# A change to a kernel

A Trainium2 kernel in raw Bass. Each change is traced through the code before it is run; then its result is given, and at the end why.

## The inputs

From the reference program:

~~~python
D_MODEL = 1024
BATCH = 1
SEQ = 256
DEPTH = 1
RWKV_HEADS = 8
RWKV_HEAD_DIM = 64
RWKV_WIDTH = RWKV_HEADS * RWKV_HEAD_DIM
DECAY_LORA = 64
ICLR_LORA = 64
GATE_LORA = 128
ATTN_HEADS = 8
ATTN_HEAD_DIM = 64
ATTN_WIDTH = ATTN_HEADS * ATTN_HEAD_DIM
MOBA_BLOCK = 256
MOBA_TOP_K = 3
Q_CHUNK = 128
POOL_WINDOWS = (2, 4, 8, 16)
POOL_GROUPS = 4
POOL_GROUP_DIM = 128
POOL_WIDTH = POOL_GROUPS * POOL_GROUP_DIM
N_BRANCH = 3
D_FF = 4 * D_MODEL
RMS_EPS = 1e-6
GN_EPS = 64e-5
NEG_INF = -1e30
RWKV_IN = 3 * RWKV_WIDTH + DECAY_LORA + ICLR_LORA + GATE_LORA
ATTN_IN = 3 * ATTN_WIDTH
GATE_IN = N_BRANCH * D_MODEL
N_IN = RWKV_IN + ATTN_IN + POOL_WIDTH + GATE_IN
kernel_name = 'hybrid_rwkv7_moba_pool_gated_block'
_drawn_inputs = setup_inputs
def setup_inputs(seed: int = 0) -> dict:
    key = jax.random.key(seed)
    ks = jax.random.split(key, 24)
    L, D, W = DEPTH, D_MODEL, RWKV_WIDTH
    nrm = lambda k, s: jax.random.normal(k, s, jnp.float32)
    return {
        'x': nrm(ks[0], (BATCH, SEQ, D)),
        'norm1_g': 1.0 + 0.05 * nrm(ks[1], (L, D)),
        'w_in': nrm(ks[2], (L, D, N_IN)) * D ** -0.5,
        'shift_mu': jax.random.uniform(ks[3], (L, RWKV_IN), jnp.float32),
        'w0': jax.random.uniform(ks[4], (L, W), jnp.float32, minval=-6.0, maxval=-1.0),
        'w_up': nrm(ks[5], (L, DECAY_LORA, W)) * 0.5 * DECAY_LORA ** -0.5,
        'a0': 0.5 * nrm(ks[6], (L, W)),
        'a_up': nrm(ks[7], (L, ICLR_LORA, W)) * 0.5 * ICLR_LORA ** -0.5,
        'g_up': nrm(ks[8], (L, GATE_LORA, W)) * GATE_LORA ** -0.5,
        'k_k': 0.85 + 0.05 * nrm(ks[9], (L, W)),
        'k_a': 1.0 + 0.05 * nrm(ks[10], (L, W)),
        'r_k': 0.1 * nrm(ks[11], (L, RWKV_HEADS, RWKV_HEAD_DIM)),
        'lnx_g': 1.0 + 0.05 * nrm(ks[12], (L, W)),
        'lnx_b': 0.01 * nrm(ks[13], (L, W)),
        'qn_g': 1.0 + 0.05 * nrm(ks[14], (L, ATTN_HEAD_DIM)),
        'kn_g': 1.0 + 0.05 * nrm(ks[15], (L, ATTN_HEAD_DIM)),
        'pool_w': nrm(ks[16], (L, POOL_GROUPS, POOL_GROUP_DIM, POOL_GROUP_DIM)) * POOL_GROUP_DIM ** -0.5,
        'pool_scale': 1.0 + 0.1 * nrm(ks[17], (L, POOL_WIDTH)),
        'w_branch': nrm(ks[18], (L, N_BRANCH, W, D)) * W ** -0.5,
        'w_out': nrm(ks[19], (L, D, D)) * D ** -0.5,
        'norm2_g': 1.0 + 0.05 * nrm(ks[20], (L, D)),
        'w_ff1': nrm(ks[21], (L, D, D_FF)) * D ** -0.5,
        'w_ff2': nrm(ks[22], (L, D_FF, D)) * D_FF ** -0.5,
    }
def setup_inputs(seed=0):
    import zlib
    import numpy as np
    out = dict(_drawn_inputs(seed))
    spreads = {}
    factors = {'w_up': 8.0,
     'k_k': 17.884,
     'k_a': 3.54,
     'lnx_g': 4.091,
     'lnx_b': 30.041,
     'qn_g': 8.0,
     'kn_g': 8.0}
    for name, (base, spread) in spreads.items():
        noise = np.random.default_rng([zlib.crc32(name.encode()), seed]).standard_normal(out[name].shape)
        drawn = base * np.exp(spread * noise) if base else spread * noise
        out[name] = __import__('jax').numpy.asarray(drawn.astype(out[name].dtype))
    for name, factor in factors.items():
        out[name] = (out[name] * factor).astype(out[name].dtype)
    return out
~~~

## The kernel

This version passes the check below. Parts that the changes do not touch are left out, as marked.

~~~python
from contextlib import ExitStack
import numpy as np
import concourse.bass as bass
from concourse import mybir
F32 = mybir.dt.float32
F32R = mybir.dt.float32r
ALU = mybir.AluOpType
ACT = mybir.ActivationFunctionType
AX_X = mybir.AxisListType.X
P = 128
T, D = 256, 1024
TT = T // P
KD = D // P
HEADS, HD = 8, 64
W = HEADS * HD
PAIRS = HEADS // 2
N_RWKV, N_ATTN, N_POOL = 3 * W + 256, 3 * W, W
D_FF = 4 * D
RMS_EPS, GN_EPS = 1e-6, 64e-5
WINDOWS = (2, 4, 8, 16)
PAD = 16
LEVELS = 5
SLOPES = [2.0 ** (-8.0 * (h + 1) / HEADS) for h in range(HEADS)]
C_ID, C_BLK, C_CUM, C_BIAS = 0, 128, 256, 386
C_SI = C_BIAS + 384
C_LEV = C_SI + 128
C_M1T = C_LEV + LEVELS * HD
C_NEG = C_M1T + HD
C_INV = C_NEG + 256
C_ALL = C_INV + 4 * 16
V_MU, V_A0, V_KK, V_KA, V_RK, V_LG, V_LB, V_PS, V_G1, V_G2, V_QN, V_KN = 0, 14, 18, 22, 26, 30, 34, 38, 42, 50, 58, 59
V_ALL = 60
UNITS = [("feat", c) for c in (3 * W, W, W + 256, 0, 256, 2 * W, 2 * W + 256)]
UNITS += [("tok", N_RWKV + c, kh) for c in (2 * W, 0, W) for kh in range(2)]
UNITS += [("feat", N_RWKV + N_ATTN + c) for c in (0, 256)]
GATES_AT = N_RWKV + N_ATTN + N_POOL
# ... lines 37 to 43 left out
SLOTS = len(UNITS)
PIECES = 2 * SLOTS
STAGES = 3
RING = 6
FIRST_AHEAD = 3
WARM = 4
AHEAD = 5
S_VA, S_QK, S_POOL, S_GATE, S_BR, S_OUT = 7, 9, 13, 15, 27, 33
S_FF = 37
PROD_AT = {(8, 0): (0, 0), (8, 2): (0, 1), (9, 0): (1, 0), (9, 2): (1, 1)}
FIRST_XT_AT = {(8, 3): 0, (9, 3): 1}
FIRST_X_AT = {(9, 1): 0, (10, 1): 1}
BK_AT = {(9, 3): 0, (10, 3): 1}
S_LEV = 11
STEPS = 4
STEP_AT = {(15 + 2 * n, 1): (n, "U") for n in range(STEPS)}
STEP_AT.update({(16 + 2 * n, p + (n == 0)): (n, work) for n in range(STEPS) for p, work in ((0, "sa"), (2, "o"))})
MEAN_AT = {(19, 3): 0, (23, 2): 1}
SQUARE_AT = {(20, 1): 0, (23, 3): 1}
VAR_AT = {(20, 3): 0, (24, 1): 1}
ROOT_AT = {(21, 3): 0, (25, 1): 1}
S_GN = (22, 25)
S_HEAD = 15
FEAT_BANK = {0: 0, 1: 1, 2: 2, 3: 3, 4: 0, 5: 1, 6: 0, 13: 1, 14: 0}
S_TURN = (12, 14)
S_PY = 25
V_POOL_W = 2 * (S_HEAD + 2 * PAIRS) + 8
def split_places(n):
    def lead(n):
        return n + min(AHEAD, FIRST_AHEAD + n // 4)
    return range(lead(n - 1) + 1 if n else FIRST_AHEAD, min(lead(n) + 1, PIECES))
def level_place(t):
    return t - S_LEV if S_LEV <= t < S_LEV + LEVELS else None
def step_place(t, p):
    return STEP_AT.get((t, p), (None, None))
def pair_place(t, p):
    g, late = (t - S_HEAD) // 2, (t - S_HEAD) % 2
    if p == 1 and not late and 0 <= g <= PAIRS:
        return g
    return g if p == 3 and late and 0 <= g < PAIRS else None
def plan_turns():
    turn, count, signalled, ring = {}, [0] * 8, [0] * 8, [4, 5, 6, 7]
    def use(name, bank=None, dense=False):
        if bank is None:
            bank = ring[0]
            ring.append(ring.pop(0))
        turn[name] = (bank, count[bank], signalled[bank])
        count[bank] += 1
        signalled[bank] += not dense
    for i in range(4):
        use(("x", i))
    for t, u in enumerate(UNITS):
# ... lines 96 to 99 left out
        for p in range(4):
            if p == 0:
# ... lines 102 to 113 left out
                    use(("unit", t, 0), b)
                    use(("unit", t, 1), b + 1, dense=True)
                elif u[0] == "out" and u[1] == 0:
                    for tt in range(TT):
                        use(("out", u[2], tt), 2 * u[2] + tt, dense=tt == 1)
                elif u[0] == "ff1":
                    use(("ff", u[1]), dense=True)
                elif u == ("ff2", 0):
                    for b in range(4):
                        use(("mlp", b // 2, b % 2), b)
            for n in pe_uses(t, p):
                use(*n)
    return turn
def turned_place(t, p):
    return {(S_OUT - 1, 1): (0, 0), (S_OUT - 1, 2): (0, 1), (S_OUT, 1): (1, 0), (S_OUT, 3): (1, 1)}.get((t, p))
def h2_place(t, p):
    return {(S_FF - 1, 1): 0, (S_FF, 0): 1}.get((t, p))
def pe_uses(t, p):
# ... lines 132 to 140 left out
        return [(("kb", 0),), (("kb", 1),)]
    if (t, p) == (4, 3):
        return [(("g", 0),), (("g", 1),)]
    if (t, p) == (7, 3):
        return [(("vt", c),) for c in range(TT)]
    out = []
    if (t, p) == (8, 1):
        out += [(("bonus", 0),), (("bonus", 1),)]
    if t in S_TURN and p == 1:
        out += [(("qb", S_TURN.index(t), tt),) for tt in range(TT)]
    if (t, p) in PROD_AT:
        out += [(("prod", *PROD_AT[t, p], e),) for e in range(2)]
    if (t, p) in FIRST_X_AT:
        out += [(("X0", FIRST_X_AT[t, p]),)]
    if (t, p) in BK_AT:
        out += [(("bk", BK_AT[t, p], s),) for s in range(2 - BK_AT[t, p])]
    l = level_place(t)
    if l is not None:
# ... lines 159 to 182 left out
            out += [(("score", g, e),) for e in range(2)]
    if t == S_PY and p in (0, 2):
        out += [(("pool", p // 2),)]
    if turned_place(t, p):
        out += [(("mt", *turned_place(t, p)),)]
    if h2_place(t, p) is not None:
        out += [(("h2", 2 * h2_place(t, p) + i),) for i in range(2)]
    return out
def dense_ends():
    ends = {}
    for t, u in enumerate(UNITS):
        if u[0] == "feat":
            ends[("unit", t)] = 2 * t + 2
        for tt in range(TT):
            if u[0] == "branch" and tt == 1:
                ends[("unit", t, 1)] = 2 * t + 2
        if u[0] == "tok" and u[2] == 1:
            ends[("tok", u[1], 1)] = 2 * t + 2
        if u[0] == "out" and u[1] == 1:
            ends[("out", u[2], 1)] = 2 * t + 2
        if u[0] == "ff1":
            ends[("ff", u[1])] = 2 * t + 2
    return ends
DENSE_END = dense_ends()
def build_layer(nc: bass.Bass, x, w_in, w_up, w0, a_up, g_up, pool_w, w_branch, w_out, w_ff1, w_ff2, vecs, consts, out):
    turn = plan_turns()
    ctx = ExitStack()
    with ctx:
        def sb(name, shape, dt=F32):
            return ctx.enter_context(nc.sbuf_tensor(name, shape, dt))
        def sem(name):
            return ctx.enter_context(nc.semaphore(name))
        stage = sb("stage", [P, STAGES, 1024])
        w_hi = sb("w_hi", [P, RING, 1024], F32R)
        w_lo = sb("w_lo", [P, RING, 1024], F32R)
        h_hi = sb("h_hi", [P, KD, T], F32R)
        h_lo = sb("h_lo", [P, KD, T], F32R)
        y_hi = sb("y_hi", [P, KD, T], F32R)
        y_lo = sb("y_lo", [P, KD, T], F32R)
        r_hi = sb("r_hi", [P, 4, T], F32R)
        r_lo = sb("r_lo", [P, 4, T], F32R)
        xs = sb("xs", [P, TT, D])
        cst = sb("cst", [P, C_ALL])
# ... lines 226 to 275 left out
        ffs, fsq = ([flat[:, 512 * i + o:512 * i + o + 512] for i in range(2)] for o in (0, 1024))
        omu, oka, gq8 = small[:, 0:14], small[:, 14:18], small[:, 18:19]
        ss1, rs1, ss2, r2 = (small[:, 20 + 2 * i:22 + 2 * i] for i in range(4))
# ... lines 279 to 286 left out
        def col(i):
            return vec[:, i:i + 1]
        def by_channel(ap):
            return ap.unsqueeze(3).to_broadcast([P, ap.shape[1], ap.shape[2], HD])
        def wide(ap, n):
            return ap.unsqueeze(1).to_broadcast([ap.shape[0], n, ap.shape[1]])
        banks = [ctx.enter_context(nc.psum_tensor(f"bank{i}", [P, 512], F32)) for i in range(8)]
        full = [sem(f"full{i}") for i in range(8)]
        drained = [sem(f"drained{i}") for i in range(8)]
        def ps(name):
            return banks[turn[name][0]]
        def full_of(name):
            return full[turn[name][0]]
        def drained_of(name):
            return drained[turn[name][0]]
        def room(eng, name):
            b, before, _ = turn[name]
            if before:
                eng.wait_ge(drained[b], before)
            return banks[b]
        def take(eng, name):
            b, _, before = turn[name]
            if name in DENSE_END:
                eng.wait_ge(used, DENSE_END[name])
            else:
                eng.wait_ge(full[b], before + 1)
            return banks[b]
        def copied(eng, name):
            b, before, _ = turn[name]
            eng.wait_ge(drained[b], before + 1)
        x_in = [sem(f"x_in{tt}") for tt in range(TT)]
        id_in, vec_in, cst_in, mask_in, small_in, w0_in, g_in, pool_in = (
            sem(n) for n in ("id_in", "vec_in", "cst_in", "mask_in", "small_in", "w0_in", "g_in", "pool_in"))
        loaded = [sem(f"loaded{i}") for i in range(STAGES)]
        hi_done, lo_done = sem("hi_done"), sem("lo_done")
        used = sem("used")
# ... lines 323 to 338 left out
                             "yr_ready"))
        neg_ready, exps_ready, p_ready = sem("neg_ready"), sem("exps_ready"), sem("p_ready")
        ya_hi = sem("ya_hi")
        pad_ready, pool_step, pd_ready, yp_hi = (sem(n) for n in ("pad_ready", "pool_step", "pd_ready", "yp_hi"))
        m_pre, m_hi = (sem(n) for n in ("m_pre", "m_hi"))
        ss2_ready, h2_hi = sem("ss2_ready"), sem("h2_hi")
        f_hi, f_ready = sem("f_hi"), sem("f_ready")
        fin_ready, stored = sem("fin_ready"), sem("stored")
        block = ctx.enter_context(nc.Block())
        def piece_view(buf, v, slots=RING):
            kind = UNITS[v // 2][0]
            k = {"feat": 4, "ff1": 4, "ff2": 1}.get(kind, 2)
            return buf[:, v % slots].rearrange("p (k n) -> p k n", k=k)
# ... lines 352 to 366 left out
        def mix_tile(t, j):
            return UNITS[t][1] // P + j
        def mix_dst(t, j):
            m = mix_tile(t, j)
            return (rmix, kmix, vmix, lmix)[m // 4][:, m % 4]
        @block.sync
        def _(sp):
            for tt in range(TT):
                sp.dma_start(xs[:, tt], x[0, P * tt:P * tt + P, :]).then_inc(x_in[tt], 16)
            sp.dma_start(cst[:, C_ID:C_ID + P], consts[:, C_ID:C_ID + P]).then_inc(id_in, 16)
            for v in range(PIECES):
                if v >= STAGES:
                    sp.wait_ge(lo_done, v - STAGES + 1)
                sp.dma_start(piece_view(stage, v, STAGES), piece_dram(v)).then_inc(loaded[v % STAGES], 16)
                if v == 0:
                    sp.dma_start(vec[:], vecs).then_inc(vec_in, 16)
                if v == 14:
                    sp.dma_start(cst[:, C_BIAS:C_ALL], consts[:, C_BIAS:C_ALL]).then_inc(mask_in, 16)
                if v == 5:
                    sp.dma_start(lora[0:64, 0], w_up[0]).then_inc(small_in, 16)
                    sp.dma_start(lora[64:128, 1], a_up[0]).then_inc(small_in, 16)
                    sp.dma_start(w0_wide, w0[0].partition_broadcast(P)).then_inc(w0_in, 16)
                    sp.dma_start(cst[:, P:C_BIAS], consts[:, P:C_BIAS]).then_inc(cst_in, 16)
                if v == 8:
                    sp.dma_start(lora[:, 2], g_up[0]).then_inc(g_in, 16)
                if v == V_POOL_W:
                    last = ("pv", PAIRS - 1)
                    sp.wait_ge(full_of(last), turn[last][2] + 1)
                    sp.dma_start(pool_sb, pool_w[0].rearrange("g c d -> c g d")).then_inc(pool_in, 16)
            for n in range(4):
                sp.wait_ge(fin_ready, n + 1)
                tt, c = n // 2, n % 2
                sp.dma_start(out[0, P * tt:P * tt + P, 512 * c:512 * c + 512],
                             xs[:, tt, 512 * c:512 * c + 512]).then_inc(stored, 16)
            sp.wait_ge(stored, 64)
        @block.tensor
        def _(pe):
            def mm3(o, lh, ll, rh, rl, first, last):
                pe.matmul(o, lh, rh, start=first, stop=False)
                pe.matmul(o, lh, rl, start=False, stop=False)
                return pe.matmul(o, ll, rh, start=False, stop=last)
            def first_unit():
                o = room(pe, ("unit", 0))
                for half in range(2):
# ... lines 411 to 431 left out
                    if half == 1:
                        pe.wait_ge(lo_done, 2)
                        for k in range(4):
                            for j in range(2):
                                ins = pe.matmul(outs[j], wl[:, k, cols[j]], h_hi[:, 4 + k], start=False, stop=(k, j) == (3, 1))
                    ins.then_inc(used, 1)
            def part(t, p):
                u, v = UNITS[t], 2 * t + p // 2
                if p % 2 == 0:
                    pe.wait_ge(lo_done, v + 1)
                wh, wl = piece_view(w_hi, v), piece_view(w_lo, v)
                i = p % 2
                if u[0] in ("feat", "ff1"):
                    name = ("unit", t) if u[0] == "feat" else ("ff", u[1])
                    if p == 0:
                        o = room(pe, name)
                    else:
                        o = ps(name)
                    cols = slice(P * i, P * i + P)
                    for kk in range(4):
                        k = 4 * (p // 2) + kk
                        if k % 2 == 0 and u == ("ff1", 0) and i == 0:
                            copied(pe, ("h2", k // 2))
                        ins = mm3(o[:, T * i:T * i + T], wh[:, kk, cols], wl[:, kk, cols], h_hi[:, k], h_lo[:, k],
                                  (k, i) == (0, 0), (k, i) == (7, 1))
                elif u[0] == "ff2":
                    kt, buf = p // 2, 2 * (u[1] % 2)
                    if p == 0:
                        pe.wait_ge(f_ready, u[1] + 1)
                    for c in range(2):
                        name = ("mlp", i, c)
                        if u[1] == 0 and kt == 0:
                            room(pe, name)
                        ins = mm3(ps(name)[:], r_hi[:, buf + kt, P * i:P * i + P], r_lo[:, buf + kt, P * i:P * i + P],
                                  wh[:, 0, 512 * c:512 * c + 512], wl[:, 0, 512 * c:512 * c + 512],
                                  u[1] == 0 and kt == 0, u == UNITS[-1] and kt == 1)
                        if u == UNITS[-1] and kt == 1 and (i, c) != (1, 1):
                            ins.then_inc(full_of(name), 1)
                elif u[0] == "branch":
                    if p == 0:
                        if u[1] == 1:
                            copied(pe, ("pv", PAIRS - 1))
                        elif u[1] == 2:
# ... lines 475 to 503 left out
                if p % 2:
                    ins.then_inc(used, 1)
            pe.wait_ge(warm_ready, 1)
            for _ in range(WARM):
                pe.matmul(banks[3][:], flat[:, 0:P], flat[:, 0:512], start=True, stop=True)
            pe.wait_ge(id_in, 16)
            for tt in range(TT):
                for i in range(4):
# ... lines 512 to 516 left out
                    if tt == TT - 1:
                        ins.then_inc(full_of(("x", i)), 1)
            def products(c, g):
                if g == 0:
                    pe.wait_ge(ops_ready, 1)
                both = [room(pe, ("prod", c, g, e)) for e in range(2)]
                for i in range(4):
                    j, s = 2 * g + i // 2, i % 2
                    for e, o in enumerate(both):
                        ins = pe.matmul(o[halves[e], P * i:P * i + P], bk[c][halves[e], j, s, 0:HD],
                                        ar[c][halves[e], j, :, HD * s:HD * s + HD], start=True, stop=True)
                    for e, o in enumerate(both):
                        ins = pe.matmul(o[halves[1 - e], P * i:P * i + P], bk[c][halves[e], j, s, HD:P],
                                        ar[c][halves[e], j, :, HD * s:HD * s + HD], start=True, stop=True)
                        if i == 3:
                            ins.then_inc(full_of(("prod", c, g, e)), 1)
            def turn_x(l, c):
                o = room(pe, ("XT", l, c))
                for j in range(PAIRS):
                    ins = pe.transpose(o[:, P * j:P * j + P], x_c[:, c, j].rearrange("p s n -> p (s n)"), ident)
                ins.then_inc(full_of(("XT", l, c)), 1)
            def extra(t, p):
# ... lines 539 to 592 left out
                    copied(pe, ("unit", 6))
                    for c in range(TT):
                        o = room(pe, ("vt", c))
                        for j in range(PAIRS):
                            ins = pe.transpose(o[:, P * j:P * j + P], vmix[:, j, P * c:P * c + P], ident)
                        ins.then_inc(full_of(("vt", c)), 1)
                if (t, p) == (8, 1):
                    pe.wait_ge(rk_ready, 1)
                    for i in range(2):
                        o = room(pe, ("bonus", i))
                        pe.matmul(o[:], blk, att[:, 512 * i:512 * i + 512], start=True, stop=True).then_inc(full_of(("bonus", i)), 1)
                if t in S_TURN and p == 1:
                    n = S_TURN.index(t)
                    for tt in range(TT):
                        copied(pe, ("tok", N_RWKV + W * n, tt))
                        o = room(pe, ("qb", n, tt))
                        for j in range(PAIRS):
                            ins = pe.transpose(o[:, P * j:P * j + P], sq_att[tt][:, P * j:P * j + P], ident)
                        ins.then_inc(full_of(("qb", n, tt)), 1)
                if (t, p) in PROD_AT:
                    products(*PROD_AT[t, p])
                if (t, p) in FIRST_X_AT:
                    c = FIRST_X_AT[t, p]
                    pe.wait_ge(xt_ready, c + 1)
                    o = room(pe, ("X0", c))
                    for j in range(PAIRS):
                        ins = pe.transpose(o[:, P * j:P * j + P], xt_c[c][:, j].rearrange("p e n -> p (e n)"), ident)
# ... lines 620 to 774 left out
                            o = ps(("h2", i)) if tt else room(pe, ("h2", i))
# ... lines 776 to 787 left out
        def _(act):
            def high(v):
                act.wait_ge(loaded[v % STAGES], 16 * (v // STAGES + 1))
                if v >= RING:
                    act.wait_ge(used, v - RING + 1)
                nc.scalar.copy(w_hi[:, v % RING], stage[:, v % STAGES]).then_inc(hi_done, 1)
            for tt in range(TT):
                act.wait_ge(x_in[tt], 16)
                nc.scalar.activation(xn[:, tt], xs[:, tt], ACT.Square, accum_out=ss1[:, tt:tt + 1]).then_inc(ss_ready, 1)
            high(0)
            act.wait_ge(vec_in, 16)
# ... lines 799 to 806 left out
            def extra(t, p):
# ... lines 808 to 828 left out
                if (t, p) == (3, 2):
                    act.wait_ge(kkraw_ready, 1)
                    nc.scalar.activation(ksq, kkn, ACT.Square).then_inc(ksq_ready, 1)
                if (t, p) == (4, 3):
                    act.wait_ge(kk_inv, 1)
                    nc.scalar.copy(kkb.rearrange("p c (h v) -> p c h v", v=HD), by_channel(kk_tok)).then_inc(kkb_ready, 1)
                if t in S_TURN and p == 1:
                    n = S_TURN.index(t)
# ... lines 837 to 858 left out
                if (t, p) in FIRST_X_AT:
                    c = FIRST_X_AT[t, p]
                    o = take(act, ("X0", c))
                    nc.scalar.copy(x_c[:, c].rearrange("p j s n -> p (j s n)"), o[:]).then_inc(drained_of(("X0", c)), 1)
                if (t, p) in BK_AT:
                    c = BK_AT[t, p]
# ... lines 865 to 871 left out
                if l is not None and p == 0 and l > 0:
                    for c in range(TT):
                        o = take(act, ("XT", l - 1, c))
                        nc.scalar.copy(xt_c[c].rearrange("p j e n -> p (j e n)"), o[:]).then_inc(drained_of(("XT", l - 1, c)), 1)
                if l is not None and p == 2:
                    for s in range(2):
# ... lines 878 to 892 left out
                if (t, p) in SQUARE_AT:
                    c = SQUARE_AT[t, p]
                    act.wait_ge(oc_ready, c + 1)
                    nc.scalar.activation(osq, oc[c], ACT.Square).then_inc(osq_ready, 1)
                if t in S_GN and p == 3:
                    c = S_GN.index(t)
# ... lines 899 to 903 left out
                if t - 1 in S_GN and p == 1:
                    c = S_GN.index(t - 1)
                    act.wait_ge(yr_pre, c + 1)
                    nc.scalar.copy(r_hi[:, :, P * c:P * c + P], ytmp).then_inc(yr_hi_done, 1)
                g = pair_place(t, p)
                if g is not None and p == 3:
                    for e in range(2):
                        o = take(act, ("pt", g, e))
                        nc.scalar.copy(prob[e], o[:, 0:384]).then_inc(drained_of(("pt", g, e)), 1)
                if g is not None and p == 1 and g > 0:
                    o = take(act, ("pv", g - 1))
                    nc.scalar.copy(y_hi[:, g - 1], o[:, 0:T]).then_inc(ya_hi, 1)
                if g is not None and p == 1 and g < PAIRS:
                    for e in range(2):
# ... lines 918 to 936 left out
                    for i in (2 * h2_place(t, p), 2 * h2_place(t, p) + 1):
                        o = take(act, ("h2", i))
                        for kk in range(2):
                            k = 2 * i + kk
                            ins = nc.scalar.mul(h_hi[:, k], o[:, T * kk:T * kk + T], col(V_G2 + k))
                        ins.then_inc(h2_hi, 1)
                if (t, p) == (S_FF, 1):
                    for ch in range(2):
                        for tt in range(TT):
                            copied(act, ("out", ch, tt))
                    for tt in range(TT):
                        nc.scalar.activation(big[:, 2 + tt], xs[:, tt], ACT.Square, accum_out=ss2[:, tt:tt + 1])\
                          .then_inc(ss2_ready, 1)
            def finish(t):
# ... lines 951 to 957 left out
                elif t in (S_QK + 1, S_QK + 3):
                    for tt in range(TT):
                        o = take(act, ("tok", u[1], tt))
                        nc.scalar.activation(sq_att[tt], o[:], ACT.Square).then_inc(qk_sq, 1)
                elif S_GATE <= t < S_BR:
                    if u[2] == 1:
# ... lines 964 to 968 left out
                elif t == S_VA + 1:
                    for tt in range(TT):
                        name = ("tok", u[1], tt)
                        o = take(act, name)
                        nc.scalar.copy(vatt[:, tt], o[:]).then_inc(drained_of(name), 1)
                elif t in (S_POOL, S_POOL + 1):
                    i = t - S_POOL
                    act.wait_ge(pad_ready, 1)
                    o = take(act, ("unit", t))
                    nc.scalar.copy(pu[:, 2 * i:2 * i + 2, PAD:PAD + T], o[:].rearrange("p (g t) -> p g t", g=2))\
                      .then_inc(drained_of(("unit", t)), 1)
                elif u[0] == "ff1":
                    i = u[1]
                    if i >= 2:
                        act.wait_ge(f_ready, i - 1)
                    o = take(act, ("ff", i))
                    nc.scalar.activation(ffs[i % 2], o[:], ACT.Relu).then_inc(drained_of(("ff", i)), 1)
                    copied(act, ("ff", i))
                    if i >= 2:
                        act.wait_ge(used, 2 * (UNITS.index(("ff2", i - 2)) + 1))
                    nc.scalar.activation(r_hi[:, 2 * (i % 2):2 * (i % 2) + 2], ffs[i % 2].rearrange("p (k t) -> p k t", k=2),
                                         ACT.Square).then_inc(f_hi, 1)
            for t in range(SLOTS):
                step = (t, 2) in STEP_AT or (t, 3) in STEP_AT
                if t == 3:
                    extra(t, 2)
                if step:
                    extra(t, 0)
# ... lines 997 to 1014 left out
        def _(dve):
            step = [0]
            def link(ins):
                step[0] += 1
                ins.then_inc(own, 1)
                dve.wait_ge(own, step[0])
            def low(v):
                dve.wait_ge(hi_done, v + 1)
                dve.tensor_tensor(w_lo[:, v % RING], stage[:, v % STAGES], w_hi[:, v % RING].bitcast(F32), ALU.subtract)\
                   .then_inc(lo_done, 1)
            def rest(dst, src, high_part):
                return dve.tensor_tensor(dst, src, high_part.bitcast(F32), ALU.subtract)
            dve.memset(flat[:, 0:512], 1.0).then_inc(warm_ready, 1)
# ... lines 1028 to 1050 left out
            def decay_input():
                dve.wait_ge(w0_in, 16)
                for i in range(2):
                    o = take(dve, ("z", i))
                    dve.tensor_tensor(sg[:, i], o[:], w0_wide, ALU.add).then_inc(drained_of(("z", i)), 1)
            def extra(t, p):
                if (t, p) == (3, 0):
# ... lines 1058 to 1101 left out
                    dve.tensor_tensor(e_end, e_up[:, 0, :, 128:129].squeeze(2), e_dn[:, 1, :, 0:1].squeeze(2), ALU.mult)\
                       .then_inc(ops_ready, 1)
                    for j in range(PAIRS):
                        ins = dve.scalar_tensor_tensor(out=q4(att[:])[:, j], in0=rmix[:, j], scalar=col(V_RK + j), in1=k2[:, j],
                                                       op0=ALU.mult, op1=ALU.mult)
                    ins.then_inc(rk_ready, 1)
                if (t, p) == (8, 1):
                    copied(dve, ("unit", 5))
                    copied(dve, ("unit", 6))
                    for i in range(2):
                        o = take(dve, ("bonus", i))
                        dve.tensor_tensor(vmix[:, 2 * i:2 * i + 2], o[:].rearrange("p (j t) -> p j t", j=2),
                                          vmix[:, 2 * i:2 * i + 2], ALU.mult).then_inc(drained_of(("bonus", i)), 1)
                if (t, p) in PROD_AT:
                    c, g = PROD_AT[t, p]
                    if g == 0:
                        dve.wait_ge(mask_in, 16)
                    for e in range(2):
                        name = ("prod", c, g, e)
                        o = take(dve, name)
                        dve.tensor_tensor(gm[c][:, 2 * g:2 * g + 2, :, e].rearrange("p j s n -> p (j s) n"),
                                          o[:].rearrange("p (i n) -> p i n", i=4), wide(cst[:, C_SI:C_SI + P], 4), ALU.mult)\
                           .then_inc(drained_of(name), 1)
                if (t, p) in FIRST_XT_AT:
# ... lines 1126 to 1146 left out
                if t + 1 in S_TURN and p in (0, 3):
                    n = S_TURN.index(t + 1)
                    for tt in range(TT):
                        if p == 0:
                            dve.wait_ge(qk_sq, 2 * n + tt + 1)
                            link(dve.tensor_reduce(qk_tok[tt], by_head(sq_att[tt]), AX_X, ALU.add))
                            dve.tensor_scalar(qk_tok[tt], qk_tok[tt], 1.0 / HD, RMS_EPS, ALU.mult, ALU.add).then_inc(qk_ms, 1)
                        else:
                            dve.wait_ge(qk_inv, 2 * n + tt + 1)
# ... lines 1156 to 1184 left out
                if (t, p) in MEAN_AT:
# ... lines 1186 to 1189 left out
                    link(dve.tensor_scalar(gsum, gsum, -1.0 / HD, None, ALU.mult))
                    dve.tensor_tensor(heads(oc[c]), heads(oc[c]), per_head(gsum), ALU.add).then_inc(oc_ready, 1)
                if (t, p) in VAR_AT:
                    c = VAR_AT[t, p]
                    dve.wait_ge(osq_ready, c + 1)
                    link(dve.tensor_reduce(gvar, heads(osq), AX_X, ALU.add))
                    dve.tensor_scalar(gvar, gvar, 1.0 / HD, GN_EPS, ALU.mult, ALU.add).then_inc(gvar_ready, 1)
                if (t, p) in ROOT_AT:
                    c = ROOT_AT[t, p]
# ... lines 1199 to 1208 left out
                if t - 1 in S_GN and p == 1:
                    c = S_GN.index(t - 1)
                    ts = slice(P * c, P * c + P)
                    dve.wait_ge(yr_hi_done, c + 1)
                    rest(r_lo[:, :, ts], ytmp, r_hi[:, :, ts]).then_inc(yr_ready, 1)
                g = pair_place(t, p)
                if g is not None and p == 1 and g > 0:
                    dve.wait_ge(ya_hi, g)
                    o = take(dve, ("pv", g - 1))
                    rest(y_lo[:, g - 1], o[:, 0:T], y_hi[:, g - 1]).then_inc(drained_of(("pv", g - 1)), 1)
                if g is not None and p == 1 and g < PAIRS:
                    for e in range(2):
# ... lines 1221 to 1226 left out
                        for tt in range(TT):
                            w = prob[e][:, 0:P] if tt == 0 else prob[e][:, P:P + T]
                            m = 2 * e + tt
                            dve.tensor_reduce(nmax[:, m:m + 1], w, AX_X, ALU.max, negate=True).then_inc(neg_ready, 1)
                g = pair_place(t, p - 1)
                if g is not None and p == 2 and g < PAIRS:
# ... lines 1233 to 1255 left out
                if h2_place(t, p) is not None:
                    for i in (2 * h2_place(t, p), 2 * h2_place(t, p) + 1):
                        dve.wait_ge(h2_hi, i + 1)
                        o = take(dve, ("h2", i))
                        for kk in range(2):
                            k = 2 * i + kk
                            ins = dve.scalar_tensor_tensor(out=h_lo[:, k], in0=o[:, T * kk:T * kk + T], scalar=col(V_G2 + k),
                                                           in1=h_hi[:, k].bitcast(F32), op0=ALU.mult, op1=ALU.subtract)
                        ins.then_inc(drained_of(("h2", i)), 1)
                if (t, p) == (S_FF, 3):
                    dve.wait_ge(ss2_ready, 2)
                    link(dve.tensor_scalar(r2, ss2, 1.0 / D, RMS_EPS, ALU.mult, ALU.add))
                    link(dve.reciprocal(r2, r2))
            def finish(t):
                u = UNITS[t]
                if t < S_VA:
                    o = take(dve, ("unit", t))
                    dve.wait_ge(keep_part, 2 * t + 2)
                    for j in range(2):
                        dst, m = mix_dst(t, j), mix_tile(t, j)
                        ins = dve.scalar_tensor_tensor(out=dst[:, 1:T], in0=o[:, T * j:T * j + T - 1], scalar=col(V_MU + m),
                                                       in1=dst[:, 1:T], op0=ALU.mult, op1=ALU.add)
                    ins.then_inc(drained_of(("unit", t)), 1)
                elif u[0] == "branch":
                    n, ch = u[1], u[2]
                    g = 2 * n + ch
                    for tt in range(TT):
                        copied(dve, ("tok", GATES_AT + 512 * g, tt))
                        o = take(dve, ("unit", t, tt))
                        dve.scalar_tensor_tensor(out=gates[g][:, tt], in0=gates[g][:, tt], scalar=1.0, in1=o[:],
                                                 op0=ALU.add, op1=ALU.mult)\
                           .then_inc(drained_of(("unit", t, tt)), 1)
                        if n == 0:
                            copied(dve, ("unit", t, tt))
                            dve.tensor_tensor(gates[ch][:, tt], gates[ch][:, tt], gates[2 + ch][:, tt], ALU.add).then_inc(m_pre, 1)
                        if n == 2:
                            copied(dve, ("unit", t, tt))
                            dve.tensor_tensor(gates[2 + ch][:, tt], gates[2 + ch][:, tt], gates[4 + ch][:, tt], ALU.add)
                elif u[0] == "out" and u[1] == 1:
                    for tt in range(TT):
                        name = ("out", u[2], tt)
                        o = take(dve, name)
                        xc = xs[:, tt, 512 * u[2]:512 * u[2] + 512]
                        dve.tensor_tensor(xc, xc, o[:], ALU.add).then_inc(drained_of(name), 1)
                elif u[0] == "ff1":
                    i = u[1]
                    copied(dve, ("ff", i))
                    link(dve.tensor_tensor(fsq[i % 2], ffs[i % 2], ffs[i % 2], ALU.mult))
                    dve.wait_ge(f_hi, i + 1)
                    b = 2 * (i % 2)
                    rest(r_lo[:, b:b + 2], fsq[i % 2].rearrange("p (k t) -> p k t", k=2), r_hi[:, b:b + 2])\
                        .then_inc(f_ready, 1)
            for t in range(SLOTS):
                if t == 2:
                    decay_input()
                extra(t, 0)
                for v in split_places(2 * t):
                    low(v)
# ... lines 1314 to 1316 left out
                    low(v)
                extra(t, 2)
                finish(t)
                extra(t, 3)
                for v in split_places(2 * t + 1) if late else ():
                    low(v)
            for tt in range(TT):
                for c in range(2):
                    if (tt, c) == (1, 1):
                        dve.wait_ge(used, PIECES)
                        o = ps(("mlp", tt, c))
                    else:
                        o = take(dve, ("mlp", tt, c))
                    xc = xs[:, tt, 512 * c:512 * c + 512]
                    dve.scalar_tensor_tensor(out=xc, in0=o[:], scalar=r2[:, tt:tt + 1], in1=xc, op0=ALU.mult, op1=ALU.add)\
                       .then_inc(fin_ready, 1)
        @block.gpsimd
        def _(pool):
            pool.memset(minus_half, -0.5).then_inc(half_ready, 1)
            pool.memset(vtok[:], 0.0).then_inc(zero_ready, 1)
            pool.memset(s_bd[:], 0.0).then_inc(zero_ready, 1)
            pool.wait_ge(half_ready, 1)
            def inverse_root(ap, done):
                shape = list(ap.shape)
                half = minus_half if len(shape) == 2 else minus_half.unsqueeze(2)
                pool.tensor_tensor(ap, ap, half.to_broadcast(shape), ALU.pow).then_inc(done, 1)
            for tt in range(TT):
                pool.wait_ge(ms_ready, tt + 1)
                inverse_root(rs1[:, tt:tt + 1], rs_ready)
            copied(pool, ("kk",))
            inverse_root(kk_tok, kk_inv)
            def inverse_norm(n):
                for tt in range(TT):
                    pool.wait_ge(qk_ms, 2 * n + tt + 1)
                    inverse_root(qk_tok[tt], qk_inv)
            for n in range(2):
                inverse_norm(n)
            for s in range(2):
                copied(pool, ("bk", 0, s))
            pool.memset(pu[:, :, 0:PAD], 0.0).then_inc(pad_ready, 1)
            pool.memset(pt1[:, 0:PAD], 0.0).then_inc(pad_ready, 1)
            pool.memset(pt2[:, 0:PAD], 0.0).then_inc(pad_ready, 1)
            pool.wait_ge(pad_ready, 3)
            steps = 0
            for g, w in enumerate(WINDOWS):
                copied(pool, ("unit", S_POOL + g // 2))
                src, s = pu[:, g], 1
                while s < w:
                    dst = (pt1, pt2)[s.bit_length() % 2]
                    pool.tensor_tensor(dst[:, PAD:], src[:, PAD:], src[:, PAD - s:PAD + T - s], ALU.add).then_inc(pool_step, 1)
                    steps += 1
                    pool.wait_ge(pool_step, steps)
                    src, s = dst, 2 * s
                pool.tensor_tensor(pd[:, 0:PAD], src[:, PAD:2 * PAD], cst[:, C_INV + PAD * g:C_INV + PAD * g + PAD], ALU.mult)\
                    .then_inc(pool_step, 1)
                pool.tensor_scalar(pd[:, PAD:T], src[:, 2 * PAD:], 1.0 / w, None, ALU.mult).then_inc(pool_step, 1)
                steps += 2
                pool.wait_ge(pool_step, steps)
                pool.tensor_tensor(pu[:, g, PAD:], pd, pu[:, g, PAD:], ALU.subtract).then_inc(pd_ready, 1)
                pool.wait_ge(pd_ready, g + 1)
            def group_norm_root(c):
                pool.wait_ge(gvar_ready, c + 1)
                inverse_root(gvar, groot_ready)
            group_norm_root(0)
            group_norm_root(1)
# ... lines 1382 to 1404 left out
def channel_columns(shift_mu, a0, k_k, k_a, r_k, lnx_g, lnx_b, pool_scale, norm1_g, norm2_g, qn_g, kn_g):
    rows = [a.reshape(-1, P) for a in (shift_mu, a0, k_k, k_a, r_k, lnx_g, lnx_b, pool_scale, norm1_g, norm2_g)]
    rows += [np.concatenate([a, a], axis=1) for a in (qn_g, kn_g)]
    return np.ascontiguousarray(np.concatenate(rows, axis=0).T)
_WEIGHTS = ["x", "w_in", "w_up", "w0", "a_up", "g_up", "pool_w", "w_branch", "w_out", "w_ff1", "w_ff2"]
def kernel(**inputs):
# ... lines 1411 to 1418 left out
    args = [nc.dram_tensor(n, v.shape, mybir.dt.from_np(v.dtype), kind="ExternalInput").ap() for n, v in arrays.items()]
    args.append(nc.dram_tensor("out_0", (1, T, D), F32, kind="ExternalOutput").ap())
# ... lines 1421 to 1424 left out
~~~

## The check

Each version is built for the chip and then run in the instruction-level simulator with its race detector on. The run must end, and the outputs must be finite and agree with the reference within bounds. A version can fail by a data race, a semaphore race, a deadlock, NaN or inf, wrong values, a read of memory that it has not written, or a refusal by the build. The simulator fills memory that was never written with NaN and refuses most reads of bytes that still belong to an earlier tile.

## Change 1, to the kernel above

~~~diff
--- before.py
+++ after.py
@@ -66,6 +66,7 @@
 S_HEAD = 15
 FEAT_BANK = {0: 0, 1: 1, 2: 2, 3: 3, 4: 0, 5: 1, 6: 0, 13: 1, 14: 0}
 S_TURN = (12, 14)
+STORES = ((0, 0, 512), (0, 512, 512), (1, 0, 512), (1, 512, 256), (1, 768, 256))
 S_PY = 25
 V_POOL_W = 2 * (S_HEAD + 2 * PAIRS) + 8
 def split_places(n):
@@ -117,7 +118,8 @@
                     for tt in range(TT):
                         use(("out", u[2], tt), 2 * u[2] + tt, dense=tt == 1)
                 elif u[0] == "ff1":
-                    use(("ff", u[1]), dense=True)
+                    for j in range(2):
+                        use(("ff", u[1], j), 6 - 2 * (u[1] % 2) + j, dense=j == 1)
                 elif u == ("ff2", 0):
                     for b in range(4):
                         use(("mlp", b // 2, b % 2), b)
@@ -186,7 +188,7 @@
     if turned_place(t, p):
         out += [(("mt", *turned_place(t, p)),)]
     if h2_place(t, p) is not None:
-        out += [(("h2", 2 * h2_place(t, p) + i),) for i in range(2)]
+        out += [(("h2", 2 * h2_place(t, p) + i), 4 + i) for i in range(2)]
     return out
 def dense_ends():
     ends = {}
@@ -201,7 +203,7 @@
         if u[0] == "out" and u[1] == 1:
             ends[("out", u[2], 1)] = 2 * t + 2
         if u[0] == "ff1":
-            ends[("ff", u[1])] = 2 * t + 2
+            ends[("ff", u[1], 1)] = 2 * t + 2
     return ends
 DENSE_END = dense_ends()
 def build_layer(nc: bass.Bass, x, w_in, w_up, w0, a_up, g_up, pool_w, w_branch, w_out, w_ff1, w_ff2, vecs, consts, out):
@@ -215,8 +217,8 @@
         stage = sb("stage", [P, STAGES, 1024])
         w_hi = sb("w_hi", [P, RING, 1024], F32R)
         w_lo = sb("w_lo", [P, RING, 1024], F32R)
-        h_hi = sb("h_hi", [P, KD, T], F32R)
-        h_lo = sb("h_lo", [P, KD, T], F32R)
+        h_two = sb("h_two", [P, 2, KD, T], F32R)
+        h_hi, h_lo = h_two[:, 0], h_two[:, 1]
         y_hi = sb("y_hi", [P, KD, T], F32R)
         y_lo = sb("y_lo", [P, KD, T], F32R)
         r_hi = sb("r_hi", [P, 4, T], F32R)
@@ -342,7 +344,7 @@
         pad_ready, pool_step, pd_ready, yp_hi = (sem(n) for n in ("pad_ready", "pool_step", "pd_ready", "yp_hi"))
         m_pre, m_hi = (sem(n) for n in ("m_pre", "m_hi"))
         ss2_ready, h2_hi = sem("ss2_ready"), sem("h2_hi")
-        f_hi, f_ready = sem("f_hi"), sem("f_ready")
+        sq_ready, f_hi, f_ready = sem("sq_ready"), sem("f_hi"), sem("f_ready")
         fin_ready, stored = sem("fin_ready"), sem("stored")
         block = ctx.enter_context(nc.Block())
         def piece_view(buf, v, slots=RING):
@@ -393,12 +395,10 @@
                     last = ("pv", PAIRS - 1)
                     sp.wait_ge(full_of(last), turn[last][2] + 1)
                     sp.dma_start(pool_sb, pool_w[0].rearrange("g c d -> c g d")).then_inc(pool_in, 16)
-            for n in range(4):
-                sp.wait_ge(fin_ready, n + 1)
-                tt, c = n // 2, n % 2
-                sp.dma_start(out[0, P * tt:P * tt + P, 512 * c:512 * c + 512],
-                             xs[:, tt, 512 * c:512 * c + 512]).then_inc(stored, 16)
-            sp.wait_ge(stored, 64)
+            for i, (tt, at, n) in enumerate(STORES):
+                sp.wait_ge(fin_ready, i + 1)
+                sp.dma_start(out[0, P * tt:P * tt + P, at:at + n], xs[:, tt, at:at + n]).then_inc(stored, 16)
+            sp.wait_ge(stored, 16 * len(STORES))
         @block.tensor
         def _(pe):
             def mm3(o, lh, ll, rh, rl, first, last):
@@ -441,8 +441,21 @@
                     pe.wait_ge(lo_done, v + 1)
                 wh, wl = piece_view(w_hi, v), piece_view(w_lo, v)
                 i = p % 2
-                if u[0] in ("feat", "ff1"):
-                    name = ("unit", t) if u[0] == "feat" else ("ff", u[1])
+                if u[0] == "ff1":
+                    name = ("ff", u[1], i)
+                    o = room(pe, name) if p < 2 else ps(name)
+                    cols = slice(P * i, P * i + P)
+                    for kk in range(4):
+                        k = 4 * (p // 2) + kk
+                        if k % 2 == 0 and u == ("ff1", 0) and i == 0:
+                            copied(pe, ("h2", k // 2))
+                        pe.matmul(o[:].rearrange("p (s t) -> p s t", s=2), wh[:, kk, cols], h_two[:, :, k],
+                                  start=k == 0, stop=False)
+                        ins = pe.matmul(o[:, T:2 * T], wl[:, kk, cols], h_hi[:, k], start=False, stop=k == KD - 1)
+                    if p == 2:
+                        ins.then_inc(full_of(name), 1)
+                elif u[0] == "feat":
+                    name = ("unit", t)
                     if p == 0:
                         o = room(pe, name)
                     else:
@@ -450,8 +463,6 @@
                     cols = slice(P * i, P * i + P)
                     for kk in range(4):
                         k = 4 * (p // 2) + kk
-                        if k % 2 == 0 and u == ("ff1", 0) and i == 0:
-                            copied(pe, ("h2", k // 2))
                         ins = mm3(o[:, T * i:T * i + T], wh[:, kk, cols], wl[:, kk, cols], h_hi[:, k], h_lo[:, k],
                                   (k, i) == (0, 0), (k, i) == (7, 1))
                 elif u[0] == "ff2":
@@ -462,10 +473,17 @@
                         name = ("mlp", i, c)
                         if u[1] == 0 and kt == 0:
                             room(pe, name)
-                        ins = mm3(ps(name)[:], r_hi[:, buf + kt, P * i:P * i + P], r_lo[:, buf + kt, P * i:P * i + P],
-                                  wh[:, 0, 512 * c:512 * c + 512], wl[:, 0, 512 * c:512 * c + 512],
+                        lh, ll = (r[:, buf + kt, P * i:P * i + P] for r in (r_hi, r_lo))
+                        if u == UNITS[-1] and kt == 1 and (i, c) == (1, 1):
+                            for n in (0, T):
+                                w = slice(512 * c + n, 512 * c + n + T)
+                                ins = mm3(ps(name)[:, n:n + T], lh, ll, wh[:, 0, w], wl[:, 0, w], False, n > 0)
+                                if n == 0:
+                                    ins.then_inc(full_of(name), 1)
+                            continue
+                        ins = mm3(ps(name)[:], lh, ll, wh[:, 0, 512 * c:512 * c + 512], wl[:, 0, 512 * c:512 * c + 512],
                                   u[1] == 0 and kt == 0, u == UNITS[-1] and kt == 1)
-                        if u == UNITS[-1] and kt == 1 and (i, c) != (1, 1):
+                        if u == UNITS[-1] and kt == 1:
                             ins.then_inc(full_of(name), 1)
                 elif u[0] == "branch":
                     if p == 0:
@@ -940,6 +958,13 @@
                             k = 2 * i + kk
                             ins = nc.scalar.mul(h_hi[:, k], o[:, T * kk:T * kk + T], col(V_G2 + k))
                         ins.then_inc(h2_hi, 1)
+                if p == 0 and UNITS[t - 1][0] == "ff1":
+                    i = UNITS[t - 1][1]
+                    act.wait_ge(sq_ready, i + 1)
+                    if i >= 2:
+                        act.wait_ge(used, 2 * (UNITS.index(("ff2", i - 2)) + 1))
+                    nc.scalar.copy(r_hi[:, 2 * (i % 2):2 * (i % 2) + 2], fsq[i % 2].rearrange("p (k t) -> p k t", k=2))\
+                      .then_inc(f_hi, 1)
                 if (t, p) == (S_FF, 1):
                     for ch in range(2):
                         for tt in range(TT):
@@ -977,17 +1002,6 @@
                     o = take(act, ("unit", t))
                     nc.scalar.copy(pu[:, 2 * i:2 * i + 2, PAD:PAD + T], o[:].rearrange("p (g t) -> p g t", g=2))\
                       .then_inc(drained_of(("unit", t)), 1)
-                elif u[0] == "ff1":
-                    i = u[1]
-                    if i >= 2:
-                        act.wait_ge(f_ready, i - 1)
-                    o = take(act, ("ff", i))
-                    nc.scalar.activation(ffs[i % 2], o[:], ACT.Relu).then_inc(drained_of(("ff", i)), 1)
-                    copied(act, ("ff", i))
-                    if i >= 2:
-                        act.wait_ge(used, 2 * (UNITS.index(("ff2", i - 2)) + 1))
-                    nc.scalar.activation(r_hi[:, 2 * (i % 2):2 * (i % 2) + 2], ffs[i % 2].rearrange("p (k t) -> p k t", k=2),
-                                         ACT.Square).then_inc(f_hi, 1)
             for t in range(SLOTS):
                 step = (t, 2) in STEP_AT or (t, 3) in STEP_AT
                 if t == 3:
@@ -1262,6 +1276,12 @@
                             ins = dve.scalar_tensor_tensor(out=h_lo[:, k], in0=o[:, T * kk:T * kk + T], scalar=col(V_G2 + k),
                                                            in1=h_hi[:, k].bitcast(F32), op0=ALU.mult, op1=ALU.subtract)
                         ins.then_inc(drained_of(("h2", i)), 1)
+                if p == 1 and UNITS[t - 1][0] == "ff1":
+                    i = UNITS[t - 1][1]
+                    b = 2 * (i % 2)
+                    dve.wait_ge(f_hi, i + 1)
+                    rest(r_lo[:, b:b + 2], fsq[i % 2].rearrange("p (k t) -> p k t", k=2), r_hi[:, b:b + 2])\
+                        .then_inc(f_ready, 1)
                 if (t, p) == (S_FF, 3):
                     dve.wait_ge(ss2_ready, 2)
                     link(dve.tensor_scalar(r2, ss2, 1.0 / D, RMS_EPS, ALU.mult, ALU.add))
@@ -1299,12 +1319,14 @@
                         dve.tensor_tensor(xc, xc, o[:], ALU.add).then_inc(drained_of(name), 1)
                 elif u[0] == "ff1":
                     i = u[1]
-                    copied(dve, ("ff", i))
-                    link(dve.tensor_tensor(fsq[i % 2], ffs[i % 2], ffs[i % 2], ALU.mult))
-                    dve.wait_ge(f_hi, i + 1)
-                    b = 2 * (i % 2)
-                    rest(r_lo[:, b:b + 2], fsq[i % 2].rearrange("p (k t) -> p k t", k=2), r_hi[:, b:b + 2])\
-                        .then_inc(f_ready, 1)
+                    for j in range(2):
+                        o = take(dve, ("ff", i, j))
+                        dve.tensor_reduce(ffs[i % 2][:, T * j:T * j + T], o[:].rearrange("p (s t) -> p t s", s=2), AX_X, ALU.add)\
+                           .then_inc(drained_of(("ff", i, j)), 1)
+                    for j in range(2):
+                        copied(dve, ("ff", i, j))
+                    dve.scalar_tensor_tensor(out=fsq[i % 2], in0=ffs[i % 2], scalar=0.0, in1=ffs[i % 2],
+                                             op0=ALU.max, op1=ALU.mult).then_inc(sq_ready, 1)
             for t in range(SLOTS):
                 if t == 2:
                     decay_input()
@@ -1320,16 +1342,16 @@
                 extra(t, 3)
                 for v in split_places(2 * t + 1) if late else ():
                     low(v)
-            for tt in range(TT):
-                for c in range(2):
-                    if (tt, c) == (1, 1):
-                        dve.wait_ge(used, PIECES)
-                        o = ps(("mlp", tt, c))
-                    else:
-                        o = take(dve, ("mlp", tt, c))
-                    xc = xs[:, tt, 512 * c:512 * c + 512]
-                    dve.scalar_tensor_tensor(out=xc, in0=o[:], scalar=r2[:, tt:tt + 1], in1=xc, op0=ALU.mult, op1=ALU.add)\
-                       .then_inc(fin_ready, 1)
+            for tt, at, n in STORES:
+                name = ("mlp", tt, at // 512)
+                if (tt, at) == STORES[-1][:2]:
+                    dve.wait_ge(used, PIECES)
+                    o = ps(name)
+                else:
+                    o = take(dve, name)
+                xc = xs[:, tt, at:at + n]
+                dve.scalar_tensor_tensor(out=xc, in0=o[:, at % 512:at % 512 + n], scalar=r2[:, tt:tt + 1], in1=xc,
+                                         op0=ALU.mult, op1=ALU.add).then_inc(fin_ready, 1)
         @block.gpsimd
         def _(pool):
             pool.memset(minus_half, -0.5).then_inc(half_ready, 1)
~~~

### Trace

1. Hunks in order.
- `STORES` names five output pieces, the last two being halves of columns 512..1023 of token tile 1.
- `plan_turns`: each ff1 unit takes two banks, `6 - 2 * (u[1] % 2) + j`, with j=1 dense.
- `pe_uses`: h2 moves to fixed banks 4 and 5. `dense_ends` keys `("ff", i, 1)`.
- `h_two` replaces `h_hi` and `h_lo`, the same total bytes. Semaphore `sq_ready` is new.
- SP stores loop over `STORES`.
- PE ff1 uses a 512-column product against hi and lo together, plus a correction into columns 256..511.
- PE ff2 splits the last product, (i, c) = (1, 1), into two 256-column halves, signalling `full` after the first.
- ACT: the ReLU and Square block goes; a copy of `fsq` into `r_hi` arrives at p=0 of the next slot.
- DVE: a reduction from PSUM, then a fused max and multiply; the `rest` moves to p=1 of the next slot. The tail loops over `STORES`.

2. Bank turns for ff. For i=0 the banks are 6 and 7; for i=1, 4 and 5; for i=2, 6 and 7. Does h2 collide with them? `h2` 0 and 1 take banks 4 and 5 at (36, 1), and `h2` 2 and 3 take 4 and 5 at (37, 0). Slot 37 is ff 0 on 6 and 7. Slot-38-or-later ff 1 counts both h2 uses in `before`, and `room` waits for that drained count. DVE drains each h2 once. The tuples `(name, 4 + i)` match `use(*n)`. `room(pe, name) if p < 2` closes the reuse.

3. Second h2 pair. Its `room` waits until DVE drains `h2` 0 and 1 in `extra(36, 1)`, which needs `h2_hi` from ACT in the same place. None of the printed waits there needs ff. At ff1 0, p=0 waits for h2 0 and 1, p=2 for h2 2 and 3; both come before p=1 and p=3 on the PE queue. The wait removed from the feat branch was conditioned on ff1 only. No loss.

4. Is the ff arithmetic right? For k=0, `start=True` clears the bits of the whole bank and writes wh·h_hi in 0..255 and wh·h_lo in 256..511. The second matmul adds wl·h_hi to 256..511, whose bits are set. For k=1..7 all accumulate. The sum over s gives hi·hi + hi·lo + lo·hi, equal to `mm3`. `h_two[:, :, k]` is [128, 2, 256], 512 moving columns, one 2 KiB bank. Partitions stay in dim 0. The start/stop pattern closes.

5. Signals for ff. (i, 0) increments `full` at p=2, after k=7. (i, 1) is dense and ends at p=3, where `used` reaches 2t+2, the value in `DENSE_END`. DVE reads bank 6 while PE writes bank 7, so these are separate banks. The read and its counts agree.

6. DVE reduction: input [128, 256, 2] from PSUM, reduced on X to 256 values in `ffs`. One PSUM input, SBUF output, legal. Then `copied` on both banks waits for both reductions to complete, so `ffs` is read after landing. max(f, 0)·f equals relu(f)². Values close.

7. Chain for `fsq`: DVE increments `sq_ready`; ACT waits i+1, copies to `r_hi`, increments `f_hi`; DVE waits i+1 before reading `fsq` and `r_hi`. For i=2, DVE overwrites `fsq[0]`. Was ACT's i=0 read done? DVE already passed `f_hi` ≥ 1 at the slot after ff 0. The DVE `rest` of i=0 is an earlier read on the same in-order queue, and the `copied` waits on the later reductions cover it. `r_hi` and `r_lo` reuse waits for `used` past ff2 0 at i=2; DVE inherits this through `f_hi`. At t=0, `UNITS[t - 1]` is `UNITS[-1]`, which the code compares with an ff2 product, so neither branch fires.

8. Can the later `rest` stall PE? `f_ready` now rises in the following slot. The unit order of the ff part is left out. ACT's `used` wait for ff2 i-2 existed in the earlier finish(t) too, so it is not moved ahead of its producer. For the weights, high(v) waits for `used` ≥ v-5; at the places of slot t+1, v = 2t+7 needs 2t+2, which is the end of slot t. No cycle appears in printed lines. The callers of `extra` are partly left out.

9. Store counts: `fin_ready` reaches 5, with each store waiting i+1; `stored` ends at 80 = 16·5. Slices cover 0..1023 for both tiles without overlap. DMA reads columns 512..767 while DVE writes 768..1023; the bytes are disjoint. Closes.

10. The last ff2 product: is bank 3 shared in time? `("mlp", 1, 1)` was assigned `2 // 2`-style through b=3, so it is `banks[3]`. PE runs three matmuls on `ps(name)[:, 0:256]` and, when `n == 0`, does `ins.then_inc(full_of(name), 1)`. It then issues three matmuls on `ps(name)[:, 256:512]` of the same bank, with no wait between them.

11. DVE side of that bank. The fourth entry is (1, 512, 256), not the last, so `take` waits only for `full[3]` ≥ before+1, the signal just given. It then reads `o[:, 0:256]`. Only the fifth entry waits `used` ≥ PIECES. Nothing makes PE wait for that DVE read, or DVE for the second half's matmuls. The bytes are disjoint, columns 0..255 against 256..511, and the values would be complete: accumulation with `start=False` clears no bits. But both accesses cover all 128 partitions, hence the same bank in every quadrant.

12. Does disjointness of columns excuse it? The Trainium skill's PSUM page says it does not: a TensorE write and a VectorE read in one bank and quadrant at once raise `PSUM_COLLISION`, even at disjoint columns, and it asks for guarding by bank, not address. The earlier version had DVE wait for `used` ≥ PIECES before any touch of bank 3. That protection is gone for the first half. DVE may reach entry four late, after three earlier tail operations, but lateness is timing, not an order.

13. Weighing. Steps 2 to 9 close, apart from the hidden call places of `extra`. Step 11 is an unordered pair on one bank: PE's second-half matmuls and DVE's fourth tail operation. The forecast is a PSUM bank conflict reported as a data race at the kernel's tail. The remaining doubt is whether the detector judges by bank or by bytes; by bytes alone the version would pass.

Verdict before the run: it fails with a data race (chance of passing: 32 in 100).

### Result

The version failed with a data race.

~~~text
PsumBankConflict: PSUM bank conflict (core 0): DVE READ(bank3) and the earlier PE WRITE(bank3) both use PSUM bank 3, partitions 0-31, and nothing orders them: the earlier instruction is PE instruction #2787 and engine DVE is only synchronized with PE instructions through #2784.
Prior Instruction I-3645 :  PE Matmult out=[dt.float32@bank3_set+256:[[512, 128], [1, 256]]] in=[dt.float32r@w_hi_set+5888:[[6144, 128], [1, 256]], dt.float32r@r_lo_set+896:[[1024, 128], [1, 128]]] start_tensor_calc=False stop_tensor_calc=True tile_size=(128, 128) tile_position=(0, 0)  update:S[used]++1
Current Instruction I-5310 : DVE TensorScalarPtr wait:S[full3]>=13 out=[dt.float32@xs_set+1536:[[2048, 128], [1, 256]]] in=[dt.float32@bank3_set:[[512, 128], [1, 256]], dt.float32@small_set+27:[[96, 128], [1, 1]], dt.float32@xs_set+1536:[[2048, 128], [1, 256]]] op0=AluOpType.mult reverse0=False op1=AluOpType.add reverse1=False apply_transpose=False is_tensor_scalar_addr=False is_scalar_tensor_tensor=True is_tensor_tensor_scan=False negate_second_output=False  update:S[fin_ready]++1
~~~

## Trying a fix

Steps 10 and 11 found it. DVE's read of `bank3` waits only for `full3` >= 13, which covers PE through #2784; the conflicting write is PE #2787, at `bank3_set+256`. Both bank 3 entries need `used` >= `PIECES`, and the early increment must go.

~~~diff
--- before.py
+++ after.py
@@ -479,6 +479,4 @@
                                 w = slice(512 * c + n, 512 * c + n + T)
                                 ins = mm3(ps(name)[:, n:n + T], lh, ll, wh[:, 0, w], wl[:, 0, w], False, n > 0)
-                                if n == 0:
-                                    ins.then_inc(full_of(name), 1)
                             continue
                         ins = mm3(ps(name)[:], lh, ll, wh[:, 0, 512 * c:512 * c + 512], wl[:, 0, 512 * c:512 * c + 512],
@@ -1345,5 +1343,5 @@
             for tt, at, n in STORES:
                 name = ("mlp", tt, at // 512)
-                if (tt, at) == STORES[-1][:2]:
+                if name == ("mlp", 1, 1):
                     dve.wait_ge(used, PIECES)
                     o = ps(name)
~~~

Both DVE reads of bank 3 now follow the last PE matmul through `used`, so no write to that bank is left beside them. The five stores and `fin_ready` counts stay. The dropped `full[3]` increment has no remaining waiter, because ("mlp", 1, 1) is the last use of that bank. The remaining risk is a fault of values in the new ff arithmetic, which the conflict at the tail would have hidden; steps 4 and 6 found it sound. Chance of passing: 92 in 100.

The patched version passed the check.

The run confirms that with both bank 3 reads behind `used` the version passes, ff arithmetic included; it was not run on a chip. This cures the fault but gives up the overlap of the first half's read and store with the second half's matmuls, so the split `mm3` serves no reader. "the early increment must go" is false: `full[3]` has no later waiter, so leaving it would be harmless. Neither hunk was tested alone.

## Why change 1 failed

The deciding rule is in the message and in the Trainium skill's PSUM page: two engines on one bank and quadrant have to be ordered even at disjoint columns. Before the change, DVE's single read of bank 3 waited for `used` ≥ `PIECES`, after the last matmul. A chip would be at risk too: overlapping accesses raise `PSUM_COLLISION`, and readers mostly get wrong data. Whether these two overlap in time was not run.

The trace in hindsight. The forecast was right. Steps 10 to 12 decided it. Step 10's `2 // 2` is a slip: for b=3 the code computes `3 // 2` and `3 % 2`, which gives ("mlp", 1, 1) on bank 3, so its conclusion holds. The result settles step 13's doubt: the detector judges by bank and partitions, since it objected to disjoint columns. Step 8 rested partly on the unseen unit order and callers of `extra`. The patched version keeps the ff rework of steps 2 to 8 and the five stores of step 9, and its pass agrees with their conclusions as far as the check reaches.

To carry over. When a matmul output is split so a reader can start on its first part, check whether both parts share a PSUM bank and quadrant. If they do, the read must be ordered against every write to that bank and quadrant, not only those to its own columns: either the reader waits for the last write, or the later writes wait for the read.
